# A change to a kernel

A Trainium2 kernel in raw Bass. Each change is traced through the code before it is run; then its result is given, and at the end why.

## The inputs

From the reference program:

~~~python
D_MODEL = 1024
BATCH = 1
SEQ = 1024
DEPTH = 2
DEC_BATCH = 8
DEC_SEQ = 1
PAST_LEN = 8192
PAGE_SIZE = 128
N_META = 16
CHUNK = 64
N_MIXERS = 2
N_GLA_LAYERS = (DEPTH + 1) // 2
N_SSD_LAYERS = DEPTH // 2
NORM_EPS = 1e-6
GLA_HEADS = 4
GLA_DK = D_MODEL // 2
GLA_DV = D_MODEL
GLA_HK = GLA_DK // GLA_HEADS
GLA_HV = GLA_DV // GLA_HEADS
GLA_RANK = 16
GLA_TAU = 16.0
GLA_IN = 2 * GLA_DK + 2 * GLA_DV + GLA_RANK
SSD_EXPAND = 2
SSD_DINNER = SSD_EXPAND * D_MODEL
SSD_HEADDIM = 64
SSD_HEADS = SSD_DINNER // SSD_HEADDIM
SSD_GROUPS = 4
SSD_HPG = SSD_HEADS // SSD_GROUPS
SSD_STATE = 128
SSD_CONV = 4
SSD_CONV_DIM = SSD_DINNER + 2 * SSD_GROUPS * SSD_STATE
SSD_IN = SSD_DINNER + SSD_CONV_DIM + SSD_HEADS
kernel_name = "hybrid_gla_ssd_meta_decoder_step"
_drawn_inputs = setup_inputs
def setup_inputs(seed: int = 0) -> dict:
    key = jax.random.key(seed)
    ks = jax.random.split(key, 24)
    f32 = jnp.float32
    nrm = lambda k, shape, s: jax.random.normal(k, shape, f32) * s
    dt0 = jnp.exp(jax.random.uniform(ks[17], (N_SSD_LAYERS, SSD_HEADS), f32,
                                     np.log(1e-3).astype(np.float32), np.log(1e-1).astype(np.float32)))
    return {
        "x_prompt": nrm(ks[0], (BATCH, SEQ, D_MODEL), 1.0),
        "x_sample": nrm(ks[1], (DEC_BATCH, DEC_SEQ, D_MODEL), 1.0),
        "state_gla": nrm(ks[2], (N_GLA_LAYERS, DEC_BATCH, GLA_HEADS, GLA_HK, GLA_HV), 0.1),
        "state_ssm": nrm(ks[3], (N_SSD_LAYERS, DEC_BATCH, SSD_HEADS, SSD_HEADDIM, SSD_STATE), 0.1),
        "state_conv": nrm(ks[4], (N_SSD_LAYERS, DEC_BATCH, SSD_CONV - 1, SSD_CONV_DIM), 1.0),
        "meta_tokens": nrm(ks[5], (N_META, D_MODEL), 1.0),
        "pre_norm": 1.0 + nrm(ks[6], (DEPTH, D_MODEL), 0.02),
        "post_norm": 1.0 + nrm(ks[7], (DEPTH, D_MODEL), 0.02),
        "gla_w_in": nrm(ks[8], (N_GLA_LAYERS, D_MODEL, GLA_IN), D_MODEL ** -0.5),
        "gla_w_gate_up": nrm(ks[9], (N_GLA_LAYERS, GLA_RANK, GLA_DK), GLA_RANK ** -0.5),
        "gla_b_gate": nrm(ks[10], (N_GLA_LAYERS, GLA_DK), 0.1),
        "gla_w_norm": 1.0 + nrm(ks[11], (N_GLA_LAYERS, GLA_DV), 0.02),
        "gla_w_out": nrm(ks[12], (N_GLA_LAYERS, GLA_DV, D_MODEL), GLA_DV ** -0.5),
        "ssd_w_in": nrm(ks[13], (N_SSD_LAYERS, D_MODEL, SSD_IN), D_MODEL ** -0.5),
        "ssd_conv_w": nrm(ks[14], (N_SSD_LAYERS, SSD_CONV, SSD_CONV_DIM), SSD_CONV ** -0.5),
        "ssd_conv_b": nrm(ks[15], (N_SSD_LAYERS, SSD_CONV_DIM), 0.02),
        "ssd_dt_bias": dt0 + jnp.log(-jnp.expm1(-dt0)),
        "ssd_a_log": jnp.log(jax.random.uniform(ks[18], (N_SSD_LAYERS, SSD_HEADS), f32, 1.0, 16.0)),
        "ssd_d_skip": 1.0 + nrm(ks[19], (N_SSD_LAYERS, SSD_HEADS), 0.1),
        "ssd_w_norm": 1.0 + nrm(ks[20], (N_SSD_LAYERS, SSD_DINNER), 0.02),
        "ssd_w_out": nrm(ks[21], (N_SSD_LAYERS, SSD_DINNER, D_MODEL), SSD_DINNER ** -0.5),
    }
def setup_inputs(seed=0):
    import zlib
    import numpy as np
    out = dict(_drawn_inputs(seed))
    spreads = {}
    factors = {}
    for name, (base, spread) in spreads.items():
        noise = np.random.default_rng([zlib.crc32(name.encode()), seed]).standard_normal(out[name].shape)
        drawn = base * np.exp(spread * noise) if base else spread * noise
        out[name] = __import__('jax').numpy.asarray(drawn.astype(out[name].dtype))
    for name, factor in factors.items():
        out[name] = (out[name] * factor).astype(out[name].dtype)
    return out
~~~

## The kernel

This version passes the check below. Parts that the changes do not touch are left out, as marked.

~~~python
from contextlib import ExitStack
from dataclasses import dataclass
import concourse.bass as bass
from concourse import mybir
F32 = mybir.dt.float32
F32R = mybir.dt.float32r
I32 = mybir.dt.int32
ALU = mybir.AluOpType
ACT = mybir.ActivationFunctionType
P = 128
D = 1024
KT = D // P
NS = 8
NM = 16
SEQ = 1024
C0 = NS + NM
T = C0 + SEQ
STEPS = 1 + SEQ // P
EPS = 1e-6
U = 4
# ... lines 21 to 24 left out
SH = 32
# ... lines 26 to 36 left out
GROUP_STEPS = [list(range(5)), list(range(5, STEPS))]
# ... lines 38 to 41 left out
UNITS = [(L, G, u) for L in range(2) for G in range(2) for u in range(U)]
EVENTS = [(u, s) for G in range(2) for u in range(U) for s in GROUP_STEPS[G]]
def step_cols(s):
    return (0, C0) if s == 0 else (C0 + P * (s - 1), P)
def group_of(s):
    return 0 if s < 5 else 1
def ev(u, s):
    return 5 * u + s if s < 5 else 5 * U + 4 * u + s - 5
# ... lines 50 to 70 left out
class Plan:
# ... lines 72 to 75 left out
        for L, G, u in UNITS:
# ... lines 77 to 85 left out
        self.at = (0, 0)
        self.fill_in(self.skeleton())
    def unit(self, L, G, u):
# ... lines 89 to 93 left out
        if u == 0:
            steps, b = GROUP_STEPS[G], len(pieces)
# ... lines 96 to 116 left out
        if L == 0:
# ... lines 118 to 120 left out
            for j in range(TILES[0]):
                tile(j, "gated" if j >= 4 else "plain")
                if u == 0 and j < U:
                    for g in groups:
                        pieces.append(Piece("head", L, G, u, j, g))
        else:
            for j in range(TILES[1]):
                tile(j, "conv" if j < 6 else "gated")
                if u == 0 and j == 2:
                    pieces.append(Piece("sizes", L, G, u, -1, 0))
                    if G == 0:
                        pieces.append(Piece("columns", L, G, u, -1, 0))
                if G == 1 and j >= 7:
                    pieces.append(Piece("tail", L, G, u, j - 7, 0))
    def before(self, i, tasks):
        self.early.setdefault(max(i, 0), []).extend(tasks)
    def skeleton(self):
        tasks = []
        def stage(L, name, e, first_only=False):
# ... lines 140 to 146 stand in the diff
                    if s == GROUP_STEPS[group_of(s)][0]:
                        tasks.append(("mark", k))
                    tasks.append(("load", L, u, s))
                    if (L, u, s) == (1, U - 1, GROUP_STEPS[1][2]):
                        tasks.extend(("r_in", L, q) for q in GROUP_STEPS[1])
                else:
                    tasks.append((name, L, u, s))
        gla = [("distance", 1), ("keys", 0), ("levels", 0), ("decay", 1), ("turn", -1), ("fill", 0.5), ("load", 2),
               ("fill", 0.5), ("samples", 0.4), ("state", 0), ("fill", 0.5), ("attend", 0), ("scale", 1),
               ("products", -1), ("weight", 0, 0), ("values", 1), ("square", 0), ("r_add", -2), ("r_in", -1),
               ("fill", 0.5), ("lows",), ("fill", 0.5), ("weight", 1, 0), ("r_square", -1), ("r_out", -2),
               ("fill", 0.5), ("lows",)]
        ssd = [("decay_first", 1), ("samples", 0.8), ("decay_last", 1), ("scan", 0), ("fill", 0.5), ("lows",),
               ("weight", 3, 1), ("fill", 0.5), ("gates", 0), ("load", 2), ("lows",), ("fill", 0.3), ("norm", 0),
               ("inputs", 1), ("products_late", -1), ("weight", 0, 0), ("fill", 0.5), ("lows",), ("fill", 0.5),
               ("products_first", -1), ("turn", 0), ("square", 0), ("weight", 1, 0), ("r_add", -2), ("r_in", -1),
               ("fill", 0.3), ("lows",), ("weight", 2, 0), ("fill", 0.3), ("r_square", -1), ("r_out", -2), ("fill", 0.3)]
        start = [(0, ("load", 0)), (0, ("load", 1)), (0, ("values", 0)), (0, ("distance", 0)), (0, ("decay", 0)),
                 (0, ("scale", 0))]
        between = [(0, ("turn", 0)), ("fill", 0.5), (0, ("products", 0)), (1, ("load", 0)), (1, ("load", 1)),
                   (0, ("r_add", -1)), (0, ("r_out", -1)), (0, ("r_in", 0)), ("fill", 0.8), (0, ("r_square", 0)),
                   (1, ("decay", 0)), ("fill", 0.5), (1, ("inputs", 0)), ("fill", 0.8), (0, ("r_add", 0)),
                   (0, ("r_out", 0)), ("fill", 0.7)]
        end = [(1, ("products", 0)), (1, ("r_add", -1)), (1, ("r_out", -1)), (1, ("r_in", 0)), (1, ("r_square", 0)),
               (1, ("r_add", 0)), (1, ("r_out", 0))]
# ... lines 172 to 179 left out
        for L, steps in enumerate((gla, ssd)):
            for e, (u, s) in enumerate(EVENTS):
                G = group_of(s)
                group = GROUP_STEPS[G]
                share = 0.4 if s == 0 else 1.0
                for name, *at in steps:
                    if name == "fill":
                        tasks.append(("fill", at[0] * share))
                    elif name == "samples":
                        if s == 0:
                            if L == 1:
                                tasks.append(("meta", u))
# ... lines 192 to 212 left out
                if L == 1 and ((G, u, s) == (0, U - 1, 2) or (G == 1 and u < U - 1 and s == group[0])):
# ... lines 214 to 267 left out
        self.at = (i, p + 1) if p + 1 < piece.parts else (i + 1, 0)
# ... lines 269 to 281 left out
    def fill_in(self, tasks):
        marks = [i for i, t in enumerate(tasks) if t[0] == "mark"]
        assert [tasks[i][1] for i in marks] == list(range(len(UNITS)))
        for i, task in enumerate(tasks):
            if task[0] == "mark":
                self.pieces_to(self.goal(task[1]))
                if task[1] + 1 < len(UNITS):
                    end = marks[task[1] + 1]
                    room = sum(t[1] for t in tasks[i:end] if t[0] == "fill")
                    base = self.spent(self.at)
                    rate = (self.goal(task[1] + 1) - base) / room
                    filled = 0.0
                else:
                    rate = 0.0
            elif task[0] == "fill":
                if rate:
                    filled += task[1]
                    self.pieces_to(base + rate * filled)
            elif task[0] == "weight":
                self.high(("out", task[1]))
            elif task[0] == "lows":
                self.low_now()
            else:
                self.order.append(task)
def hybrid_kernel(nc, x_prompt, x_sample, state_gla, state_ssm, state_conv, meta_tokens, pre_norm,
                  post_norm, gla_w_in, gla_w_gate_up, gla_b_gate, gla_w_norm, gla_w_out, ssd_w_in,
                  ssd_conv_w, ssd_conv_b, ssd_dt_bias, ssd_a_log, ssd_d_skip, ssd_w_norm, ssd_w_out,
# ... lines 309 to 315 stand in the diff
             w_in=(gla_w_in[0], ssd_w_in[0]), w_out=(gla_w_out[0], ssd_w_out[0]), w_up=gla_w_gate_up[0],
             state_gla=state_gla, gla_prompt=gla_prompt, gla_sample=gla_sample, state_ssm=state_ssm,
             ssm_prompt=ssm_prompt, ssm_sample=ssm_sample, state_conv=state_conv, conv_prompt=conv_prompt,
             conv_sample=conv_sample, gla_w_norm=gla_w_norm, ssd_w_norm=ssd_w_norm, gla_b_gate=gla_b_gate,
             conv_w=ssd_conv_w, conv_b=ssd_conv_b, dt_bias=ssd_dt_bias, a_log=ssd_a_log, d_skip=ssd_d_skip)
    plan = Plan()
    with ExitStack() as top:
        def holder(stack, prefix):
            def sb(name, shape, dt=F32):
                return stack.enter_context(nc.sbuf_tensor(prefix + name, shape, dt))
            return sb
        sb = holder(top, "")
        m = {}
        with ExitStack() as ctx:
            m["last_rows"] = holder(ctx, "")("last_rows", [P, len(GROUP_STEPS[1]), D])
        m["h"] = sb("h", [P, 2, KT, GROUP_LEN[0]], F32R)
        m["y"] = sb("y_acc", [P, STEPS, D])
        m["w"] = sb("w", [P, 2, 2, KT, P], F32R)
        m["raw"] = sb("w_raw", [P, 2, D])
        m["ident"] = sb("ident", [P, P])
        m["tri"] = sb("tri", [P, P])
        m["tri0"] = sb("tri0", [C0, C0])
        m["ones"] = sb("ones", [P, P])
        m["power"] = sb("power", [P, 1])
# ... lines 340 to 346 stand in the diff
        m["pre"], m["cu"], m["th"] = sb("before_conv", [P, 2, 515]), sb("conv", [P, 2, 512]), sb("stage", [P, RING, 512])
        m["ctail"], m["cvp"], m["cvo"] = sb("conv_tail", [P, 24, 3]), sb("conv_cols", [P, 24, 11]), sb("conv_rows", [11, 2, 256])
        m["S"] = sb("states", [P, 1024])
        for name, shape in (("dt", [P, STEPS, SH]), ("ac", [P, STEPS, SH]), ("cols", [P, 16, 2, NS]),
                            ("dskip", [P, SH]), ("sc", [P, 24, 3, NS]), ("bias", [SH, 1]), ("alog", [SH, 1]),
                            ("aexp", [SH, 1]), ("sample_sizes", [SH, 2, NS])):
            m[name] = sb("t_" + name, shape)
        m["banks"] = [top.enter_context(nc.psum_tensor(f"bank{i}", [P, 512], F32)) for i in range(8)]
        with ExitStack() as ctx:
            g = Gla.memory(holder(ctx, "g_"))
        with ExitStack() as ctx:
            s = Ssd.memory(holder(ctx, "s_"))
        m["wo"] = (g["wo"], s["wo"])
        sem = nc.alloc_semaphore
        with nc.cleanup_on_exit():
            W = Weights(m, d, sem, plan)
            rows = Rows(m, d, sem, plan)
# ... lines 364 to 369 left out
            W.piece_done, W.handed = pieces.done, gla.handed
            rows.added_to, rows.old_turned = (gla.added, ssd.added), pieces.old_turned
            rows.h_free = pieces.all_done
# ... lines 373 to 375 left out
def program(block, plan, W, rows, gates, sizes, consts, pieces, layers):
# ... lines 377 to 379 left out
    def _(sp):
        first = [task for task in order if task[0] == "n_in"][:len(GROUP_STEPS[0])]
        for task in first:
            rows.load_norm(sp, task[1], task[2])
        W.load(sp, 0)
        W.load(sp, 1)
        consts.load(sp)
        gates.load(sp)
        sizes.load(sp)
        for task in order:
            name, *at = task
            if name == "wload":
                if at[0] < len(plan.weights):
                    W.load(sp, *at)
            elif name == "store":
                pieces.store(sp, *at)
            elif name == "load":
                layers[at[0]].load(sp, *at[1:])
# ... lines 398 to 405 stand in the diff
            elif name == "park":
                ssd.park(sp, *at)
            elif name == "unpark":
                ssd.unpark(sp, *at)
        gla.all_saved(sp)
        pieces.all_stored(sp)
        rows.all_stored(sp)
        sizes.all_moved(sp)
    @block.gpsimd
    def _(pool):
        consts.prepare(pool)
        rows.prepare(pool)
        for task in order:
            name, *at = task
            if name == "piece" and at == [10, 0]:
                gla.prepare(pool)
                gla.first_samples(pool)
            elif name == "sample":
                layers[at[0]].pool_sample(pool, *at[1:])
            elif name == "n_square":
# ... lines 426 to 431 stand in the diff
                ssd.pool_keep(pool, *at)
            elif name == "decay" and at == [1, 0, 0]:
                ssd.prepare(pool)
                ssd.first_samples(pool)
        gla.samples_out(pool)
        ssd.samples_out(pool)
    @block.scalar
    def _(act):
        for task in order:
            name, *at = task
            if name == "high":
                W.high(act, *at)
            elif name == "evac":
                pieces.act_evac(act, *at)
            elif name == "finish":
                pieces.act_finish(act, *at)
            elif name == "store":
# ... lines 449 to 472 left out
    def _(dve):
        gla.clear(dve)
        for task in order:
# ... lines 476 to 486 left out
            elif name == "r_add":
                rows.add(dve, *at)
# ... lines 489 to 510 left out
            elif name == "meta":
# ... lines 512 to 517 left out
    def _(pe):
        consts.wait_made(pe)
        for task in order:
# ... lines 521 to 539 left out
            elif name == "meta":
# ... lines 541 to 549 left out
class Constants:
    def __init__(self, m, d, sem):
        self.m = m
        self.rows = m["S"][0:24, :].rearrange("p (i c) -> p i c", i=8)
# ... lines 554 to 556 left out
        self.parts = [(src.rearrange("(a p) -> a p", p=P), n) for src, n in parts]
    def load(self, sp):
        for i, (src, n) in enumerate(self.parts):
            sp.dma_start(self.rows[0:n, i, :], src).then_inc(self.loaded, 16)
    def prepare(self, pool):
# ... lines 562 to 565 left out
        pool.affine_select(out=ident[:, :], in_=ident[:, :], compare_op=ALU.not_equal, fill=1.0,
                           base=0, pattern=[[-1, P]], channel_multiplier=1).then_inc(made, 1)
        pool.affine_select(out=tri[:, :], in_=tri[:, :], compare_op=ALU.is_ge, fill=0.0,
                           base=0, pattern=[[1, P]], channel_multiplier=-1).then_inc(made, 1)
# ... lines 570 to 575 left out
    def pe_turn(self, pe, bank):
        pe.wait_ge(self.loaded, 16 * len(self.parts))
        for i, (_, n) in enumerate(self.parts):
# ... lines 579 to 588 left out
class Weights:
# ... lines 590 to 599 left out
        L, G, u, j = self.plan.tiles[w]
# ... lines 601 to 612 left out
    def load(self, sp, i):
# ... lines 614 to 616 left out
        if kind == "in":
            L, G, u, j = self.plan.tiles[w]
            src = self.d["w_in"][L].rearrange("(k p) f -> p k f", p=P)
            if j == TILES[L]:
                n, c = (GR, GLA_COLS["g"]) if L == 0 else (SH, SSD_COLS["dt"])
                sp.dma_start(self.raw(i)[:, :, 0:n], src[:, :, c:c + n]).then_inc(self.raw_in[i % 2], 16)
                sp.dma_start(self.raw(i)[:, :, n:P], src[:, :, n:P]).then_inc(self.raw_in[i % 2], 16)
            else:
                c = self.column(w)
                sp.dma_start(self.raw(i), src[:, :, c:c + P]).then_inc(self.raw_in[i % 2], 16)
# ... lines 627 to 635 left out
    def out_products(self, pe, L, u, s, half, yt, bank):
        G, wo, tiles, n = group_of(s), self.m["wo"][L], WOUT[L], step_cols(s)[1]
        for k in range(tiles):
            if half == 0 and s == GROUP_STEPS[G][0]:
# ... lines 640 to 645 left out
        L, G, u, k = w
        t = u * WOUT[L] + k + (16 if L == 0 else 0)
        return self.m["wn"][:, t:t + 1]
    def high(self, act, i):
# ... lines 650 to 655 left out
        else:
            L, G, u, k = w
            if (G, u) != (0, 0):
                act.wait_ge(self.out_done[L], 2 * ev(u, GROUP_STEPS[G][0]))
# ... lines 660 to 668 left out
        else:
            dve.scalar_tensor_tensor(out=self.part(i, 1), in0=self.raw(i), scalar=self.norm_column(w), in1=hi,
                                     op0=ALU.mult, op1=ALU.subtract).then_inc(self.w_lo, 1)
class Rows:
    RUNS = {("n", 0, 0): 0, ("n", 0, 1): 0, ("r", 0, 0): 1, ("n", 1, 0): 2, ("r", 0, 1): 3, ("n", 1, 1): 4,
            ("r", 1, 0): 5, ("r", 1, 1): 5}
    def __init__(self, m, d, sem, plan):
        self.m, self.d = m, d
        self.jobs = {}
        for task in plan.order:
            if task[0] in ("n_square", "r_square"):
                self.jobs[(task[0][0], *task[1:])] = len(self.jobs)
        self.squares, n = {}, 0
        for task in plan.order:
            if task[0] in ("n_square", "r_square"):
                n += 2
                self.squares[(task[0][0], *task[1:])] = n
            elif task[0] == "square":
# ... lines 687 to 702 stand in the diff
                  5: (self.n_scaled, 18)}
        if run:
            sp.wait_ge(*scaled[run])
        src = self.d["pre" if kind == "n" else "post"][L:L + 1, :]
        sp.dma_start(self.m["pw"][:, :], src.to_broadcast([P, D])).then_inc(self.pw_in, 16)
    def load_norm(self, sp, L, s):
# ... lines 709 to 717 stand in the diff
            copies = [(0, d["xp"][0, P * (s - 1):P * s, :])]
        if L == 0 and G == 1 and first:
            self.old_turned(sp)
        for p0, src in copies:
            sp.dma_start(self.m["y"][p0:p0 + src.shape[0], s, :], src).then_inc(self.n_in[s % 5], 16)
# ... lines 723 to 764 stand in the diff
        pool.wait_ge(self.ready, 2)
    def square(self, act, job):
        kind, L, s = job
        n, m, j = step_cols(s)[1], self.m, self.jobs[job]
        if kind == "n":
            act.wait_ge(self.n_in[s % 5], self.arrived(L, s))
        for half in range(2):
            if kind == "r":
                act.wait_ge(self.added_to[L], 2 * ev(U - 1, s) + half + 1)
            before = self.squares[job] - 2 + half
            if before:
                act.wait_ge(self.squared, before)
            act.activation(m["junk"][0:n, :], m["y"][0:n, s, 512 * half:512 * half + 512], ACT.Square,
                           accum_out=m["stats"][0:n, half, j:j + 1]).then_inc(self.squared, 1)
    def root(self, pool, job):
        n, st, j = step_cols(job[2])[1], self.m["stats"], self.jobs[job]
        pool.wait_ge(self.squared, self.squares[job])
        pool.tensor_tensor(st[0:n, 2, j:j + 1], st[0:n, 0, j:j + 1], st[0:n, 1, j:j + 1],
                           ALU.add).then_inc(self.meant, 1)
        pool.wait_ge(self.meant, 2 * j + 1)
        pool.tensor_scalar(st[0:n, 2, j:j + 1], st[0:n, 2, j:j + 1], 1.0 / D, EPS, ALU.mult,
                           ALU.add).then_inc(self.meant, 1)
        pool.wait_ge(self.meant, 2 * j + 2)
        pool.tensor_tensor(st[0:n, 3, j:j + 1], st[0:n, 2, j:j + 1], self.m["power"][0:n, :],
                           ALU.pow).then_inc(self.rooted, 1)
    def rstd(self, job):
        j = self.jobs[job]
        return self.m["stats"][0:step_cols(job[2])[1], 3, j:j + 1]
    def scale(self, dve, L, s):
        n, job, row = step_cols(s)[1], ("n", L, s), self.m["y"][:, s, :]
        dve.wait_ge(self.pw_in, 16 * (self.RUNS[("n", L, group_of(s))] + 1))
        dve.wait_ge(self.rooted, self.jobs[job] + 1)
        dve.scalar_tensor_tensor(out=row[0:n, :], in0=row[0:n, :], scalar=self.rstd(job), in1=self.m["pw"][0:n, :],
                                 op0=ALU.mult, op1=ALU.mult).then_inc(self.n_scaled, 1)
    def add(self, dve, L, s):
        n, job, row, j = step_cols(s)[1], ("r", L, s), self.m["y"][:, s, :], L * STEPS + s
        dve.wait_ge(self.pw_in, 16 * (self.RUNS[("r", L, group_of(s))] + 1))
# ... lines 802 to 813 stand in the diff
        for a in range(4):
            f = (4 * half + a) * P
            last = pe.transpose(bank[:, a * n:a * n + n], self.m["y"][0:n, s, f:f + P], self.m["ident"][0:n, 0:n])
        return last
    def columns(self, s, half, part):
        c, n = step_cols(s)
        c -= GROUP_COL[group_of(s)]
        return self.m["h"][:, part, 4 * half:4 * half + 4, c:c + n]
class Gates:
    def __init__(self, m, d, sem, up):
        self.m, self.d, self.up = m, d, up
        (self.up_in, self.absd, self.exped, self.logged, self.summed, self.scanned) = (
            sem("gate_" + x) for x in ("up_in", "absd", "exped", "logged", "summed", "scanned"))
        self.stored = [sem(f"gate_stored{i}") for i in range(2)]
    def room(self, G):
        q, n = GROUP_STEPS[G], GROUP_LEN[G]
        room = self.m["y"][:, q[0]:q[-1] + 1, :].rearrange("p s d -> p (s d)")
# ... lines 831 to 837 left out
    def count(self, G, u, g):
        return 2 * u + g + 1 if G == 0 else 2 * U + u + 1
# ... lines 840 to 847 left out
    def act_head(self, act, G, u, g, bank):
        if u >= 2:
            act.wait_ge(self.scanned, U * G + u - 1)
# ... lines 851 to 853 left out
    def dve_head(self, dve, G, u, g, bank):
# ... lines 855 to 858 left out
        return dve.tensor_scalar(t2[:, self.span(G, g)], bank[:, 0:CGS[g][1]], self.m["bg"][:, u:u + 1], 0.0,
                                 ALU.add, ALU.min)
    def act_log(self, act, G, u):
# ... lines 862 to 864 left out
        act.wait_ge(self.exped, U * G + u + 1)
        act.activation(t1, t1, ACT.Ln, bias=1.0).then_inc(self.logged, 1)
    def dve_sum(self, dve, G, u):
        t1, t2 = (x[u % 2] for x in self.room(G)[0:2])
        i = U * G + u + 1
# ... lines 870 to 874 left out
        for s in GROUP_STEPS[G]:
            a, n = step_cols(s)
            a -= GROUP_COL[G]
            a, n = (NS, NM) if s == 0 else (a, n)
            last = dve.tensor_tensor_scan(t2[:, a:a + n], self.m["ones"][:, 0:n], t1[:, a:a + n], 0.0, ALU.mult,
                                          ALU.add)
        last.then_inc(self.scanned, 1)
    def store(self, sp, G, u):
        sp.wait_ge(self.scanned, U * G + u + 1)
        c, n = GROUP_COL[G], GROUP_LEN[G]
        sp.dma_start(self.d["gq"][u, 2 * P:3 * P, c:c + n], self.room(G)[1][u % 2]).then_inc(self.stored[u % 2], 16)
class Sizes:
    def __init__(self, m, d, sem):
# ... lines 888 to 892 left out
        q = m["y"][:, GROUP_STEPS[1][0]:STEPS, :].rearrange("p s d -> p (s d)")
        self.old = q[0:3 * NS, 0:CONV]
    def room(self, G):
        q, n = GROUP_STEPS[G], GROUP_LEN[G]
        room = self.m["y"][:, q[0]:q[-1] + 1, :].rearrange("p s d -> p (s d)")
        return [room[0:SH, i * n:(i + 1) * n] for i in range(3)]
    def load(self, sp):
# ... lines 900 to 904 left out
        sp.dma_start(m["dskip"][:, :], d["d_skip"].to_broadcast([P, SH])).then_inc(self.small_in, 16)
# ... lines 906 to 920 left out
    def act_low(self, act, G, g, bank):
        if (G, g) == (0, 0):
            act.wait_ge(self.small_in, 48)
        act.activation(self.room(G)[0][:, self.span(G, g)], bank[0:SH, 0:CGS[g][1]], ACT.Abs,
                       bias=self.m["bias"][:, :]).then_inc(self.absd, 1)
    def dve_low(self, dve, G, g, bank):
        dve.wait_ge(self.absd, g + 1)
        return dve.tensor_scalar(self.room(G)[1][:, self.span(G, g)], bank[0:SH, 0:CGS[g][1]], self.m["bias"][:, :],
                                 0.0, ALU.add, ALU.max)
# ... lines 930 to 937 left out
    def dve_sum(self, dve, G):
        t1, t2, ac = self.room(G)
        dve.wait_ge(self.logged, G + 1)
        dve.tensor_tensor(t2, t2, t1, ALU.add).then_inc(self.dt_done, 1)
# ... lines 942 to 947 left out
        for s in GROUP_STEPS[G]:
            a, n = step_cols(s)
            a -= GROUP_COL[G]
            a, n = (NS, NM) if s == 0 else (a, n)
            last = dve.tensor_tensor_scan(ac[:, a:a + n], self.m["ones"][0:SH, 0:n], t1[:, a:a + n], 0.0, ALU.mult,
                                          ALU.add)
        last.then_inc(self.scanned, 1)
    def act_samples(self, act, G):
        act.wait_ge(self.scanned, G + 1)
        if G == 0:
            both = self.m["sample_sizes"]
            act.activation(both[:, 0, :], self.room(G)[2][:, 0:NS], ACT.Exp).then_inc(self.ea_done, 1)
            act.activation(both[:, 1, :], self.room(G)[1][:, 0:NS], ACT.Copy).then_inc(self.ea_done, 1)
    def store(self, sp, G):
        sp.wait_ge(self.scanned, G + 1)
        c, n = GROUP_COL[G], GROUP_LEN[G]
        sp.dma_start(self.d["acd"][:, c:c + n], self.room(G)[2]).then_inc(self.stored, 16)
    def pe_turn(self, pe, G, bank):
# ... lines 966 to 969 left out
        q = GROUP_STEPS[G]
        for i, s in enumerate(q):
            c, n = step_cols(s)
            c -= GROUP_COL[G]
            pe.transpose(bank[0:n, i * SH:(i + 1) * SH], t2[:, c:c + n], ident[0:SH, 0:SH])
            last = pe.transpose(bank[0:n, 160 + i * SH:160 + (i + 1) * SH], ac[:, c:c + n], ident[0:SH, 0:SH])
        return last
    def pe_columns(self, pe, bank):
        pe.wait_ge(self.ea_done, 2)
        both = self.m["sample_sizes"][:, :, :].rearrange("p i b -> p (i b)")
        for h in range(SH):
            a, rows = h // 2, slice(HD * (h % 2), HD * (h % 2) + HD)
            last = pe.matmul(bank[rows, 2 * NS * a:2 * NS * (a + 1)],
                             self.m["ident"][0:SH, h:h + 1].to_broadcast([SH, HD]), both, start=True, stop=True)
# ... lines 984 to 986 left out
    def act_keep(self, act, G, bank):
        q = GROUP_STEPS[G]
        rows = ((slice(0, 1), C0), (slice(1, len(q)), P)) if G == 0 else ((slice(0, len(q)), P),)
        for steps, n in rows:
            for name, at in (("dt", 0), ("ac", 160)):
                view = bank[0:n, at:at + 160].rearrange("p (s h) -> p s h", h=SH)[:, steps, :]
# ... lines 993 to 995 left out
class Pieces:
    def __init__(self, m, d, sem, plan, W, rows, gates, sizes, consts):
        self.m, self.d, self.plan, self.W, self.rows, self.gates, self.sizes = m, d, plan, W, rows, gates, sizes
# ... lines 999 to 1001 left out
        self.done, self.tanhed, self.convolved, self.silued, self.packed, self.n_high = (
            sem("piece_" + x) for x in ("done", "tanhed", "convolved", "silued", "packed", "n_high"))
# ... lines 1004 to 1040 left out
    def wait_free(self, engine, i):
        engine.wait_ge(self.free[i % 3], i // 3 + 1)
    def wait_slot(self, engine, i):
        q = self.stage[i]
        if q >= RING:
            engine.wait_ge(self.stored[q % RING], 16 * (q // RING))
    def wait_finished(self, engine, i):
        if self.list[i].kind == "conv":
            engine.wait_ge(self.silued, self.conv[i] + 1)
        else:
            self.wait_free(engine, i)
# ... lines 1052 to 1055 left out
    def all_done(self, engine):
        engine.wait_ge(self.done, len(self.list))
    def all_free(self, engine):
        for i in range(len(self.list) - 3, len(self.list)):
            self.wait_free(engine, i)
    def old_turned(self, engine):
        for i in self.olds:
            self.wait_free(engine, i)
# ... lines 1064 to 1067 left out
    def pe_piece(self, pe, i, part):
# ... lines 1069 to 1101 left out
        last.then_inc(self.done, 1)
# ... lines 1103 to 1115 left out
    def act_evac(self, act, i):
        p, bank, m = self.list[i], self.bank(i), self.m
        n = CGS[p.g][1]
        act.wait_ge(self.done, i + 1)
# ... lines 1120 to 1162 left out
    def dve_drain(self, dve, i):
# ... lines 1164 to 1174 left out
        elif p.kind == "gated":
            dve.wait_ge(self.tanhed, self.tanhs[i])
            self.wait_slot(dve, i)
            dve.scalar_tensor_tensor(out=self.slot(i)[:, 0:n], in0=self.work(i)[:, 0:n], scalar=1.0, in1=bank[:, 0:n],
                                     op0=ALU.add, op1=ALU.mult).then_inc(self.free[i % 3], 1)
        elif p.kind == "conv":
# ... lines 1181 to 1187 left out
            def tap(k):
                return dve.scalar_tensor_tensor(out=u[:, off:n], in0=x[:, k:k + w], scalar=cw[:, k, a:a + 1],
                                                in1=u[:, off:n], op0=ALU.mult, op1=ALU.add)
# ... lines 1191 to 1197 left out
            if p.g == 0:
                self.mark(dve.tensor_tensor(u[:, 0:NS], u[:, 0:NS], m["sc"][:, a, 0, :], ALU.add))
# ... lines 1200 to 1224 left out
        elif p.kind in ("head", "low") and p.g == GROUP_CGS[p.G][-1]:
# ... lines 1226 to 1232 left out
    def old_products(self, dve, i):
# ... lines 1234 to 1240 left out
        for k in (1, 2):
            dve.wait_ge(self.chain, last)
            last = self.mark(dve.tensor_tensor(sc[:, :, 0, :], sc[:, :, 0, :], sc[:, :, k, :], ALU.add))
    def consts_kept(self, engine):
        for i, p in enumerate(self.list):
            if p.kind == "consts":
                self.wait_free(engine, i)
    def dve_finish(self, dve, i):
        p = self.list[i]
        n = CGS[p.g][1]
        if p.kind == "conv":
            dve.wait_ge(self.tanhed, self.tanhs[i])
            dve.scalar_tensor_tensor(out=self.slot(i)[:, 0:n], in0=self.slot(i)[:, 0:n], scalar=1.0,
                                     in1=self.work(i)[:, 0:n], op0=ALU.add, op1=ALU.mult).then_inc(self.silued, 1)
    def store(self, sp, i):
# ... lines 1256 to 1269 left out
        elif i in self.stage:
            self.wait_finished(sp, i)
            c, n = CGS[p.g]
            if p.L == 0:
                row = (0, 1, 3, 4, 5, 6)[p.j]
                dst = d["gq"][p.u, row * P:(row + 1) * P, c:c + n]
            else:
                dst = d["sq"][p.u, p.j * P:(p.j + 1) * P, c:c + n]
            sp.dma_start(dst, self.slot(i)[:, 0:n]).then_inc(self.stored[self.stage[i] % RING], 16)
# ... lines 1279 to 1281 left out
class Gla:
    @staticmethod
    def memory(sb):
        return dict(
            wo=sb("w_out", [P, 2, 2, D], F32R), up=sb("gate_up", [GR, U * HK]), mask=sb("lmask", [P, 7, P]),
# ... lines 1287 to 1295 left out
    def __init__(self, m, d, sem, mem, W, gates, pieces):
        self.m, self.d, self.W, self.gates, self.pieces, self.rows = m, d, W, gates, pieces, pieces.rows
        self.t = mem
        self.TA, self.TB, L0, L1, self.O = m["banks"][3:8]
        self.L = (L0, L1)
        self.S = m["S"][:, :].rearrange("p (u v) -> p u v", u=U)
# ... lines 1302 to 1315 left out
    def handed(self, engine):
        engine.wait_ge(self.added, 2 * len(EVENTS))
        self.samples_out(engine)
    def load(self, sp, u, s):
        e, (c, n) = ev(u, s), step_cols(s)
        G = group_of(s)
        if s == GROUP_STEPS[G][0]:
# ... lines 1323 to 1329 left out
        sp.dma_start(self.tokens(u, s), self.d["gq"][u, :, c:c + n].rearrange("(t p) c -> p t c", p=P)).then_inc(
            self.ck_in[e % 2], 16)
    def store_state(self, sp, u, s):
        if s == STEPS - 1:
            sp.wait_ge(self.s_new, ev(u, s) + 1)
            sp.dma_start(self.d["gla_prompt"][0, 0, u], self.S[:, u, :]).then_inc(self.s_saved, 16)
    def all_saved(self, sp):
        sp.wait_ge(self.s_saved, 16 * U)
    def prepare(self, pool):
# ... lines 1339 to 1354 left out
        for v, h, off in views:
            pool.affine_select(out=v, in_=v, compare_op=ALU.is_ge, fill=0.0, base=-off,
                               pattern=[[-2 * h, v.shape[1]], [0, h]],
# ... lines 1358 to 1360 left out
        for v, h, off in views:
            pool.affine_select(out=v, in_=v, compare_op=ALU.is_ge, fill=0.0, base=off + h - 1,
                               pattern=[[2 * h, v.shape[1]], [0, h]],
                               channel_multiplier=-1).then_inc(consts, 1)
        n += len(views)
        pool.affine_select(out=rowsel[:, NS:NS + 1], in_=rowsel[:, NS:NS + 1], compare_op=ALU.is_ge,
                           fill=0.0, base=-NS, pattern=[[0, 1]], channel_multiplier=1).then_inc(consts, 1)
        n += 1
        pool.wait_ge(consts, n)
        pool.tensor_tensor(mask[:, 0, :], mask[:, 0, :], mask[:, 1, :], ALU.add).then_inc(consts, 1)
        assert n + 1 == self.CONSTS
    def states(self, out, i):
        u, b = divmod(i, 4)
# ... lines 1374 to 1382 left out
    def pool_sample(self, pool, u, i):
# ... lines 1384 to 1386 left out
        if i + SAMPLES - 1 < 4 * U:
            self.load_sample(pool, i + SAMPLES - 1)
    def samples_out(self, pool):
        for i in range(SAMPLES):
            pool.wait_ge(self.ss_out[i], 16 * ((4 * U + SAMPLES - 1 - i) // SAMPLES))
    def root(self, pool, u, s):
# ... lines 1393 to 1397 left out
        pool.tensor_scalar(t["omean"][0:n, q], t["osum"][0:n, q], 1.0 / HV, EPS, ALU.mult,
                           ALU.add).then_inc(self.meant, 1)
# ... lines 1400 to 1402 left out
    def dve_distance(self, dve, u, s):
# ... lines 1404 to 1416 left out
        for li, h in enumerate(sizes):
            v = b.rearrange("p (b w) -> p b w", w=2 * h)
            dve.tensor_tensor(E[:, li, off:n].rearrange("p (b w) -> p b w", w=2 * h), v,
                              v[:, :, h - 1:h].to_broadcast([P, v.shape[1], 2 * h]), ALU.subtract)
# ... lines 1421 to 1504 left out
        x, E, L = self.tokens(u, s), t["E"][:, e % 2, :, :], self.L
# ... lines 1506 to 1524 left out
    def dve_levels(self, dve, u, s):
# ... lines 1526 to 1530 left out
        part = sum(len(gla_masks(q)) for _, q in EVENTS[:e])
# ... lines 1532 to 1569 left out
    def dve_sample(self, dve, u, i):
# ... lines 1571 to 1573 left out
        for b in range(2):
            c = 2 * (i % 4) + b
            dve.scalar_tensor_tensor(out=t["ss"][:, i % SAMPLES, b, :], in0=t["ss"][:, i % SAMPLES, b, :],
                                     scalar=t["eb"][:, e % 2, c:c + 1], in1=self.L[i % 2][:, b * HV:(b + 1) * HV],
                                     op0=ALU.mult, op1=ALU.add).then_inc(self.ss_new, 1)
    def pe_state(self, pe, u, s):
# ... lines 1580 to 1583 left out
        else:
            self.output_free(pe, e)
            pe.wait_ge(self.k_turned, sum(1 for _, q in EVENTS[:e + 1] if q))
# ... lines 1587 to 1589 left out
    def dve_state(self, dve, u, s):
# ... lines 1591 to 1595 left out
        else:
            dve.scalar_tensor_tensor(out=S, in0=S, scalar=t["eb"][:, e % 2, n - 1:n], in1=self.TB[:, P:P + HV],
                                     op0=ALU.mult, op1=ALU.add).then_inc(self.s_new, 1)
# ... lines 1599 to 1615 left out
        before = self.rows.squares[("square", 0, u, s)] - 1
# ... lines 1617 to 1651 left out
    def act_products(self, act, u, s):
        t, e, n = self.t, ev(u, s), step_cols(s)[1]
        if s in (0, 5):
            for i in range(2):
                act.wait_ge(self.gates.stored[i], 16 * 2 * (group_of(s) + 1))
# ... lines 1657 to 1678 left out
def add_products(dve, y, bank, rstd):
    return dve.scalar_tensor_tensor(out=y, in0=bank, scalar=rstd, in1=y, op0=ALU.mult, op1=ALU.add)
class Ssd:
    @staticmethod
    def memory(sb):
        return dict(
            wo=sb("w_out", [P, 4, 2, D], F32R), ck=sb("chunk", [P, 2, 6, P]), zc=sb("z", [P, 2, 4, P]),
            acb=sb("decay", [P, 2, HPG, P]), el=sb("e_last", [P, 2, HPG]), wl=sb("w_last", [P, 2, HPG]),
            ea=sb("e_sum", [P, 2, HPG]), bt=sb("b_turned", [P, P]), cbm=sb("cb", [P, P]), xdt=sb("xdt", [P, 512]),
            xw=sb("xw", [P, 512]), y=sb("ys", [P, 512]), ythi=sb("yt_hi", [P, 4, P], F32R),
# ... lines 1689 to 1692 left out
        self.m, self.d, self.W, self.sizes, self.pieces, self.rows, self.gla = m, d, W, sizes, pieces, pieces.rows, gla
# ... lines 1694 to 1722 left out
    def load(self, sp, u, s):
        t, d, e, (c, n) = self.t, self.d, ev(u, s), step_cols(s)
        G = group_of(s)
        if s == GROUP_STEPS[G][0]:
# ... lines 1727 to 1735 left out
        sp.dma_start(self.tokens(u, s), d["sq"][u, 0:6 * P, c:c + n].rearrange("(t p) c -> p t c", p=P)).then_inc(
            self.ck_in[e % 2], 16)
        sp.dma_start(self.decay(u, s), d["acd"][HPG * u:HPG * u + HPG, c:c + n].unsqueeze(0).to_broadcast(
# ... lines 1739 to 1741 left out
        sp.dma_start(t["zc"][:, e % 2, :, 0:n], d["sq"][u, 6 * P:10 * P, c:c + n].rearrange(
# ... lines 1743 to 1752 left out
    def prepare(self, pool):
        self.gla.handed(pool)
        row = self.t["meta_row"]
        pool.memset(row[:, :], 1.0).then_inc(self.consts, 1)
        pool.memset(self.t["yc"][:, :, :], 0.0).then_inc(self.consts, 1)
        pool.wait_ge(self.consts, 2)
        pool.affine_select(out=row[:, :], in_=row[:, :], compare_op=ALU.is_ge, fill=0.0, base=-NS,
# ... lines 1760 to 1762 left out
    def load_sample(self, pool, i):
        u, b = divmod(i, NS)
# ... lines 1765 to 1771 left out
    def pool_sample(self, pool, u, b):
# ... lines 1773 to 1776 left out
        if i + SAMPLES - 1 < NS * U:
            self.load_sample(pool, i + SAMPLES - 1)
    def samples_out(self, pool):
        for i in range(SAMPLES):
            pool.wait_ge(self.ss_out[i], 16 * ((NS * U + SAMPLES - 1 - i) // SAMPLES))
        pool.wait_ge(self.s_saved, 16 * U)
    def root(self, pool, u, s):
# ... lines 1784 to 1788 left out
        pool.tensor_scalar(t["ymean"][0:n, q], t["ysum"][0:n, q], 1.0 / 512, 4 * EPS, ALU.mult,
                           ALU.add).then_inc(self.meant, 1)
# ... lines 1791 to 1799 left out
        L, ac = self.decay(u, s), self.m["ac"]
# ... lines 1801 to 1845 left out
        L, x = self.decay(u, s), self.tokens(u, s)
# ... lines 1847 to 1873 left out
    def spread_four(self, pe, u, b0, bank_b, bank_c):
        x = self.tokens(u, 0)
        for row, bank in ((4, bank_b), (5, bank_c)):
            for i in range(4):
                last = pe.matmul(bank[:, i * P:(i + 1) * P], x[:, row, b0 + i:b0 + i + 1].to_broadcast([P, P]),
# ... lines 1879 to 1898 left out
    def dve_sample(self, dve, u, b):
# ... lines 1900 to 1905 left out
        for j in range(4):
            last = dve.scalar_tensor_tensor(out=st[:, j, :], in0=B, scalar=xdc[:, j, b:b + 1], in1=st[:, j, :],
                                            op0=ALU.mult, op1=ALU.add)
        last.then_inc(self.ss_new, 1)
    def dve_answer(self, dve, u, b):
# ... lines 1911 to 1919 left out
        for j in range(4):
            last = dve.tensor_tensor_reduce(out=y[:, j * P:(j + 1) * P], in0=st[:, j, :], in1=C, scale=1.0, scalar=0.0,
                                            op0=ALU.mult, op1=ALU.add, accum_out=self.t["yc"][:, j, b:b + 1])
# ... lines 1923 to 1939 left out
    def dve_meta(self, dve, u):
# ... lines 1941 to 1944 left out
        elif u == 0:
            dve.wait_ge(self.gla.s_saved, 16 * U)
        dve.tensor_copy(self.S[:, u % 2, :], self.SU[:, :]).then_inc(self.s_new, 1)
    def pe_scan(self, pe, u, s):
        t, e, n = self.t, ev(u, s), step_cols(s)[1]
        x, G = self.tokens(u, s), self.decay(u, s)
        if s:
            self.banks_free(pe, e)
            if s == GROUP_STEPS[1][0]:
# ... lines 1954 to 1961 left out
        if s == GROUP_STEPS[1][0] and u:
# ... lines 1963 to 1967 left out
    def dve_scan(self, dve, u, s):
# ... lines 1969 to 1982 left out
        if s:
# ... lines 1984 to 1987 left out
            dve.tensor_tensor(S, S, self.SU[:, :], ALU.add).then_inc(self.s_new, 1)
# ... lines 1989 to 1995 left out
        own = dve.tensor_tensor(y[0:n, :], y[0:n, :], self.Y[0][0:n, :], ALU.add)
        if s:
            self.link(dve, own)
            dve.wait_ge(self.chain, from_state)
            dve.tensor_tensor(y[0:n, :], y[0:n, :], xw[0:n, :], ALU.add).then_inc(self.y_summed, 1)
        else:
            self.mark(own)
    def last_unit(self, u, s):
        return (group_of(s), u) == (1, U - 1)
# ... lines 2005 to 2024 left out
    def dve_gate(self, dve, u, s):
        e, n, y = ev(u, s), step_cols(s)[1], self.t["y"]
        if s == 0:
            dve.wait_ge(self.inter, e + 1)
            dve.wait_ge(self.chain, self.links)
            dve.tensor_tensor(y[0:n, :], y[0:n, :], self.Y[1][0:n, :], ALU.add).then_inc(self.y_summed, 1)
# ... lines 2031 to 2038 left out
        before = self.rows.squares[("square", 1, u, s)] - 1
# ... lines 2040 to 2073 left out
    def act_products(self, act, u, s):
        t, e, n = self.t, ev(u, s), step_cols(s)[1]
        if s in (0, 5):
            act.wait_ge(self.sizes.stored, 16 * (group_of(s) + 1))
# ... lines 2078 to 2093 left out
    def kept(self, u):
        return self.X if u == U - 1 else self.Y[0]
    def pe_keep(self, pe, u):
        e = ev(u, STEPS - 1)
        pe.wait_ge(self.s_new, e + 1)
        pe.wait_ge(self.skipped, e + 1)
        if u < U - 1:
# ... lines 2101 to 2106 left out
    def act_keep(self, act, u):
        act.wait_ge(self.s_turned, u + 1)
        for i in range(SAMPLES):
            act.wait_ge(self.ss_out[i], 16 * ((NS * U + SAMPLES - 1 - i) // SAMPLES))
# ... lines 2111 to 2115 left out
_OUTS = [(1, SEQ, D), (NS, 1, D), (1, 1, U, HK, HV), (1, 1, SH, HD, P), (1, 1, 3, CONV),
         (1, NS, U, HK, HV), (1, NS, SH, HD, P), (1, NS, 3, CONV)]
def kernel(**inputs):
# ... lines 2119 to 2124 left out
    for name in _INS:
        a = _np.ascontiguousarray(inputs[name])
        arrays[f"in_{name}_dram"] = a
        args.append(nc.dram_tensor(f"in_{name}_dram", a.shape, _mybir.dt.from_np(a.dtype), kind="ExternalInput").ap())
    for i, shape in enumerate(_OUTS):
        args.append(nc.dram_tensor(f"out_{i}_dram", shape, _mybir.dt.float32, kind="ExternalOutput").ap())
# ... lines 2131 to 2133 left out
~~~

## The check

Each version is built for the chip and then run in the instruction-level simulator with its race detector on. The run must end, and the outputs must be finite and agree with the reference within bounds. A version can fail by a data race, a semaphore race, a deadlock, NaN or inf, wrong values, a read of memory that it has not written, or a refusal by the build. The simulator fills memory that was never written with NaN and refuses most reads of bytes that still belong to an earlier tile. The race detector takes semaphore waits and drains, with what follows from them, as order. Queue order serves between TensorE's matmuls and transposes, except in the row-tile case below; on another engine it does not order a compute instruction's write after an earlier compute instruction's read, whatever the distance. It also counts as data races, when nothing orders them, two engines on one PSUM bank and 32-partition quadrant, reads included; two matmuls from different row tiles of one tiling mode into one bank and quadrant; and two Pool instructions in which different Q7 cores both read or both write the same 16 partitions, the cores being counted from each operand's start partition. A wait on an engine's compute instruction covers its earlier compute instructions. Most reads of SBUF or PSUM bytes last written under another tensor's name are refused, padding included.

## Change 1, to the kernel above

~~~diff
--- before.py
+++ after.py
@@ -140,7 +140,7 @@
             if 0 <= e < len(EVENTS):
                 u, s = EVENTS[e]
                 if name.startswith("r_"):
-                    if u == U - 1 and not (name == "r_in" and L == 1 and s in GROUP_STEPS[1]):
+                    if u == U - 1 and not (name == "r_in" and L == 1):
                         tasks.append((name, L, s))
                 elif name == "load":
                     k = UNITS.index((L, group_of(s), u))
@@ -309,7 +309,7 @@
                   y_prompt, y_sample, gla_prompt, ssm_prompt, conv_prompt, gla_sample, ssm_sample,
                   conv_sample):
     d = {}
-    for name, shape in (("gq", [U, 7 * P, T]), ("sq", [U, 10 * P, T]), ("acd", [SH, T]), ("x1", [T, D]),
+    for name, shape in (("gq", [U, 7 * P, T]), ("sq", [U, 10 * P, T]), ("acd", [SH, T]), ("meta_rows", [NM, D]),
                         ("parked", [U, P, 512])):
         d[name] = nc.dram_tensor(f"kept_{name}", shape, F32, kind="Internal").ap()
     d.update(xp=x_prompt, xs=x_sample, meta=meta_tokens, pre=pre_norm, post=post_norm, yp=y_prompt, ys=y_sample,
@@ -340,7 +340,6 @@
         m["wn"] = sb("wn", [P, 24])
         m["bg"] = sb("bg", [P, U])
         m["cw"] = sb("cw", [P, 5, 24])
-        m["rows"] = sb("x_rows", [P, 2, D])
         m["pw"] = sb("norm_weight", [P, D])
         m["junk"] = sb("squares", [P, 512])
         m["stats"] = sb("stats", [P, 4, 4 * STEPS])
@@ -398,8 +397,10 @@
             elif name == "n_in" and task not in first:
                 rows.load_norm(sp, *at)
             elif name == "r_in":
-                rows.load_residual(sp, *at)
-            elif name == "r_out":
+                rows.first_rows(sp, *at) if at[0] == 0 else rows.load_residual(sp, *at)
+            elif name == "r_add" and at[1] in (0, 5):
+                rows.weight_run(sp, "r", at[0], group_of(at[1]))
+            elif name == "r_out" and rows.added_here(*at):
                 rows.store(sp, *at)
             elif name == "turn" and at[0] == 0:
                 gla.store_state(sp, *at[1:])
@@ -426,6 +427,8 @@
                 rows.root(pool, ("n", *at))
             elif name == "r_square":
                 rows.root(pool, ("r", *at))
+            elif name == "r_out" and not rows.added_here(*at):
+                rows.accumulate(pool, *at)
             elif name == "square":
                 layers[at[0]].root(pool, *at[1:])
             elif name == "keep":
@@ -687,16 +690,24 @@
                 n += 1
                 self.squares[task] = n
         self.n_in = [sem(f"n_in{i}") for i in range(5)]
-        self.r_in = [sem(f"r_in{i}") for i in range(2)]
+        self.r_in, self.base = sem("r_in"), [sem(f"r_base{i}") for i in range(2)]
         self.x1_out = [sem(f"x1_out{i}") for i in range(2)]
         self.y_out = [sem(f"y_out{i}") for i in range(2)]
         (self.ready, self.pw_in, self.squared, self.meant, self.rooted, self.n_scaled, self.r_scaled,
          self.r_added) = (sem("row_" + x) for x in ("ready", "pw_in", "squared", "meant", "rooted",
                                                     "n_scaled", "r_scaled", "r_added"))
-    def place(self, j):
-        if j < 2 * STEPS - len(GROUP_STEPS[1]):
-            return self.m["rows"][:, j % 2, :]
-        return self.m["last_rows"][:, j - 2 * STEPS + len(GROUP_STEPS[1]), :]
+    def added_here(self, L, s):
+        return (L, group_of(s)) == (1, 1)
+    def place(self, s):
+        return self.m["last_rows"][:, s - GROUP_STEPS[1][0], :]
+    def stream(self, L, s):
+        d = self.d
+        if s:
+            return [(0, d["yp"][0, P * (s - 1):P * s, :])]
+        return [(0, d["ys"][:, 0, :]), (NS, d["meta_rows"])][0:2 - L]
+    def wait_layer(self, engine, L, s):
+        done, row0 = (self.x1_out, 1) if L == 0 else (self.y_out, 0)
+        engine.wait_ge(done[s % 2], 16 * (s // 2 + 1 + (row0 if s % 2 == 0 else 0)))
     def weight_run(self, sp, kind, L, G):
         run = self.RUNS[(kind, L, G)]
         scaled = {1: (self.n_scaled, 9), 2: (self.r_scaled, 5), 3: (self.n_scaled, 14), 4: (self.r_scaled, 9),
@@ -709,9 +720,8 @@
         d, G, (c, n) = self.d, group_of(s), step_cols(s)
         first = s == GROUP_STEPS[G][0]
         if L == 1:
-            sp.wait_ge(self.r_added, s + 1)
-            sp.wait_ge(self.x1_out[s % 2], 16 * (s // 2 + 1))
-            copies = [(0, d["x1"][c:c + n, :])]
+            self.wait_layer(sp, 0, s)
+            copies = self.stream(0, s)
         elif s == 0:
             copies = [(0, d["xs"][:, 0, :]), (NS, d["meta"])]
         else:
@@ -723,42 +733,33 @@
         if first and (L, G) != (0, 1):
             self.weight_run(sp, "n", L, G)
     def arrived(self, L, s):
-        both = 2 if s % 5 < 4 else 1
+        both = (2 if s % 5 < 4 else 1) + (1 if s % 5 == 0 else 0)
         return 16 * (both * L + (2 if s >= 5 else 1) + (1 if s % 5 == 0 else 0))
+    def first_rows(self, sp, L, s):
+        d = self.d
+        copies = [d["xp"][0, P * (s - 1):P * s, :]] if s else [d["xs"][:, 0, :], d["meta"]]
+        for (_, dst), src in zip(self.stream(L, s), copies):
+            sp.dma_start(dst, src).then_inc(self.base[s % 2], 16)
     def load_residual(self, sp, L, s):
-        d, (c, n) = self.d, step_cols(s)
-        j = L * STEPS + s
-        if s == 0 or (L, s) == (0, 5):
-            self.weight_run(sp, "r", L, group_of(s))
-        if (L, group_of(s)) == (1, 1):
-            self.h_free(sp)
-        elif j >= 2:
-            pL, ps = divmod(j - 2, STEPS)
-            out = (self.x1_out if pL == 0 else self.y_out)[ps % 2]
-            sp.wait_ge(out, 16 * (ps // 2 + 1))
-        if L == 1:
-            copies = [(0, d["x1"][c:c + n, :])]
-        elif s == 0:
-            copies = [(0, d["xs"][:, 0, :]), (NS, d["meta"])]
+        self.h_free(sp)
+        self.wait_layer(sp, 0, s)
+        sp.dma_start(self.place(s), self.stream(L, s)[0][1]).then_inc(self.r_in, 16)
+    def accumulate(self, pool, L, s):
+        pool.wait_ge(self.r_scaled, L * STEPS + s + 1)
+        if L == 0:
+            pool.wait_ge(self.base[s % 2], 16 * (s // 2 + 1 + (1 if s % 2 == 0 else 0)))
         else:
-            copies = [(0, d["xp"][0, P * (s - 1):P * s, :])]
-        for p0, src in copies:
-            sp.dma_start(self.place(j)[p0:p0 + src.shape[0], :], src).then_inc(self.r_in[j % 2], 16)
+            self.wait_layer(pool, 0, s)
+        for p0, dst in self.stream(L, s):
+            pool.dma_start(dst, self.m["y"][p0:p0 + dst.shape[0], s, :], accum_op=ALU.add).then_inc(
+                (self.x1_out if L == 0 else self.y_out)[s % 2], 16)
     def store(self, sp, L, s):
-        d, (c, n) = self.d, step_cols(s)
-        j = L * STEPS + s
-        sp.wait_ge(self.r_added, j + 1)
-        if L == 0:
-            dst, out = d["x1"][c:c + n, :], self.x1_out
-        elif s == 0:
-            n, dst, out = NS, d["ys"][:, 0, :], self.y_out
-        else:
-            dst, out = d["yp"][0, P * (s - 1):P * s, :], self.y_out
-        sp.dma_start(dst, self.place(j)[0:n, :]).then_inc(out[s % 2], 16)
+        sp.wait_ge(self.r_added, s - GROUP_STEPS[1][0] + 1)
+        sp.dma_start(self.stream(L, s)[0][1], self.place(s)).then_inc(self.y_out[s % 2], 16)
     def all_stored(self, sp):
         for i in range(2):
-            sp.wait_ge(self.x1_out[i], 16 * ((STEPS + 1 - i) // 2))
-            sp.wait_ge(self.y_out[i], 16 * ((STEPS + 1 - i) // 2))
+            self.wait_layer(sp, 0, STEPS - 1 - i)
+            self.wait_layer(sp, 1, STEPS - 1 - i)
     def prepare(self, pool):
         pool.memset(self.m["power"][:, :], -0.5).then_inc(self.ready, 1)
         pool.memset(self.m["ones"][:, :], 1.0).then_inc(self.ready, 1)
@@ -802,12 +803,11 @@
         dve.wait_ge(self.rooted, self.jobs[job] + 1)
         dve.scalar_tensor_tensor(out=row[0:n, :], in0=row[0:n, :], scalar=self.rstd(job), in1=self.m["pw"][0:n, :],
                                  op0=ALU.mult, op1=ALU.mult).then_inc(self.r_scaled, 1)
-        dve.wait_ge(self.r_scaled, j + 1)
-        dve.wait_ge(self.r_in[j % 2], self.residual_in(j))
-        x = self.place(j)[0:n, :]
-        dve.tensor_tensor(x, x, row[0:n, :], ALU.add).then_inc(self.r_added, 1)
-    def residual_in(self, j):
-        return 16 * (j // 2 + 1 + (1 if j % 2 == 0 else 0))
+        if self.added_here(L, s):
+            dve.wait_ge(self.r_scaled, j + 1)
+            dve.wait_ge(self.r_in, 16 * (s - GROUP_STEPS[1][0] + 1))
+            x = self.place(s)
+            dve.tensor_tensor(x, x, row, ALU.add).then_inc(self.r_added, 1)
     def pe_turn(self, pe, L, s, half, bank):
         n = step_cols(s)[1]
         pe.wait_ge(self.n_scaled, L * STEPS + s + 1)
~~~

### Trace

1. The hunks in order.
- `stage`: `r_in` tasks of layer 1 are no longer made at their stage. The extension at the load of `(1, U - 1, GROUP_STEPS[1][2])` still makes four, for s = 5..8.
- DRAM: `x1` goes; `meta_rows` [16, 1024] comes.
- SBUF: `m["rows"]` goes, 8 KiB per partition.
- SP: `r_in` runs `first_rows` (L = 0) or `load_residual` (L = 1). `r_add` with s in (0, 5) runs `weight_run`. `r_out` stores only where `added_here`, which is L = 1, s >= 5.
- Pool: every other `r_out` runs `accumulate`.
- `Rows`: `r_in` becomes one semaphore; `base[2]`, `stream` and `wait_layer` are new.
- `load_norm` reads `stream(0, s)`; `arrived` changes.
- `add`: the DVE addition into `last_rows` remains for L = 1, s >= 5 only.

2. Are the `n_in` counts right with two copies for (1, 0)? Semaphore 0 carries s = 0 and s = 5. L = 0 gives 2 then 1 DMAs; `arrived` gives 16·2 = 32 and 16·3 = 48. L = 1 gives 2 more, 80: 16·(3 + 1 + 1) = 80. Then s = 5: 16·(3 + 2 + 1) = 96, six DMAs. Semaphore 4 has s = 4 only: 16 and 32. Semaphore 1 at (1, 1): 16·(2 + 1) = 48, the third. The formula matches.

3. `wait_layer` counts. `x1_out[0]` gets two DMAs at s = 0, then one each at 2, 4, 6, 8. The wait for s = 0 is 16·(0 + 1 + 1) = 32, for s = 8 it is 16·6 = 96, and six DMAs exist. `x1_out[1]` for s = 7: 64, four DMAs. `y_out[0]` has one DMA at s = 0 because `[0:2 - L]` drops `meta_rows`; s = 8 waits for 80, five DMAs. `base[0]` at s = 0 waits for 32, two copies. Totals close, and `all_stored` uses s = 8 and 7.

4. New operands. `accumulate` is a Pool DMA from SBUF to DRAM with `accum_op`; the Trainium skill's DMA page ties accumulation during a DMA to the GpSimd path, so the issuer is right. `y[8:24, 0, :]` against `meta_rows` [16, 1024] fits. The destination bytes are first written by `first_rows`, and the `base` wait precedes the first addition. Layer 1 waits for `wait_layer(pool, 0, s)` before adding on the same rows, as the same page demands of accumulating DMAs.

5. Is the y row overwritten while `accumulate` still reads it? `load_norm(1, s)` writes `y[:, s, :]` after `self.wait_layer(sp, 0, s)`, and that count comes from the DMA which read the row. Closed by that line. In the other direction the accumulate waits for `r_scaled >= L * STEPS + s + 1`, the DVE write of the row.

6. Rows of `yp` in DRAM for L = 1, s >= 5: `load_residual` reads after `wait_layer(0, s)`, `store` writes after `r_added`, which itself waited for `r_in`. The norm load's read also precedes: its data goes through `n_in`, the squares and `n_scaled` before the products which lead to `r_scaled`. That order is sound. `last_rows` shares space with what is allocated after its stack closes, and `self.h_free(sp)` still stands first.

7. Can shared counts be met by mixed increments? The four `r_in` loads are issued together and the first DVE wait is for 16. Likewise `accumulate` for s = 1 and s = 3 both add to `x1_out[1]`; the old slot reuse wait, `sp.wait_ge(out, ...)`, which separated j − 2 from j, is gone. The DMA page warns that with two DMAs in flight on one semaphore an intermediate multiple of 16 does not prove the earlier has landed. This is a possible semaphore fault. Against its being reported: the former code also sent j = 14 and j = 16 onto `r_in[0]` with nothing between them and passed, so the detector may count one queue's increments in order. It stays open as a second candidate.

8. Now `weight_run` at `r_add`. Before, it ran for kind "r" under `if s == 0 or (L, s) == (0, 5)`: three runs, (0,0), (0,1) and (1,0). Now the condition is `at[1] in (0, 5)` with no condition on the layer, so it also runs for (1, 5). Is that task in the order? `stage` drops only `r_in` for L = 1; `("r_add", 1, 5)` is made at u = U − 1, s = 5, event 32, while the ssd loop is at event 34. So SP makes a fourth "r" call.

9. What does the fourth call do? `RUNS[("r", 1, 1)]` is 5, as is `RUNS[("r", 1, 0)]`. `weight_run` has no test for a run already loaded: it waits for `scaled[5] = (self.n_scaled, 18)`, which was already met by the call for (1, 0), and issues `sp.dma_start(self.m["pw"][:, :], ...)`. Loads of pw by count: n(0,0) 16, r(0,0) 32, n(1,0) 48, r(0,1) 64, n(1,1) 80, r(1,0) 96, and now r(1,1) 112.

10. Who reads `pw` then? DVE `add(1, 5)` waits for `pw_in >= 16 * (5 + 1) = 96`, the sixth load, met long before; `rooted` concerns the Pool root. Then `scalar_tensor_tensor` reads `self.m["pw"][0:n, :]`. No wait for 112 exists: 96 is the largest that `scale` or `add` forms. So the seventh DMA's write does not precede the read by any semaphore.

11. Could the read precede the write? SP would have to wait for `r_scaled >= 15` before issuing; the call waits only for `n_scaled >= 18`, and the `r_added` wait in `store` comes at `r_out`, after `r_add` of the same step. The reads of (1, 6), (1, 7) and (1, 8) follow with the same bound 96, and nothing on DVE looks at the seventh load. The earlier reads of (1, 0..4) lie at events 17 to 21, and later SP waits, partly left out, may cover them; (1, 5) needs no such help to conflict. The bytes written are the same `post` row, so the values would not change, but the accesses are a DMA write and a DVE read of one [128, 1024] area with nothing between.

12. Deadlock from the moved call? For (0, 0), SP waits for `n_scaled` 9 at `r_add` instead of earlier at `r_in`, a later place on SP; DVE `add(0, 0)` waits for 32, which that call gives. For (0, 5) the wait is `n_scaled` 14, also later than before. The Pool accumulates need `r_scaled` and, in layer 0, `base`, in layer 1 `x1_out` from Pool's own DMAs, all earlier in task order. No cycle shows in the printed lines; parts of the order are left out.

13. Weighing. Counts, operands and DRAM ordering hold. The repeated `weight_run` for (1, 5) writes `pw` beside the DVE reads of (1, 5) to (1, 8), unordered on every schedule. The shared `x1_out` and `r_in` counts are a less certain semaphore fault. The forecast is a data race on `norm_weight`.

Verdict before the run: it fails with a data race (chance of passing: 7 in 100).

### Result

The version failed with a semaphore race.

~~~text
SemaphoreRace: SP (I-481) waits for semaphore $112 x1_out0 >= 32, which can be met by Pool (I-1725) (incremented it to 16), Pool (I-1726) (incremented it to 32) and also by Pool (I-1754) (incremented it to 48), Pool (I-1776) (incremented it to 64): on hardware the wait may pass after either.
~~~

## Trying a fix

Step 7's candidate: SP's `x1_out0 >= 32` for step 0 (I-1725, I-1726) is also met by steps 2 and 4 (I-1754, I-1776). Each `accumulate` must follow its semaphore's previous increment; `base` and `r_in` need like care. Steps 8 to 11's `pw` reload must go.

~~~diff
--- before.py
+++ after.py
@@ -399,5 +399,5 @@
             elif name == "r_in":
                 rows.first_rows(sp, *at) if at[0] == 0 else rows.load_residual(sp, *at)
-            elif name == "r_add" and at[1] in (0, 5):
+            elif name == "r_add" and (at[1] == 0 or at == [0, 5]):
                 rows.weight_run(sp, "r", at[0], group_of(at[1]))
             elif name == "r_out" and rows.added_here(*at):
@@ -739,4 +739,6 @@
         d = self.d
         copies = [d["xp"][0, P * (s - 1):P * s, :]] if s else [d["xs"][:, 0, :], d["meta"]]
+        if s > 1:
+            sp.wait_ge(self.base[s % 2], 16 * (s // 2 + (1 if s % 2 == 0 else 0)))
         for (_, dst), src in zip(self.stream(L, s), copies):
             sp.dma_start(dst, src).then_inc(self.base[s % 2], 16)
@@ -749,4 +751,6 @@
         if L == 0:
             pool.wait_ge(self.base[s % 2], 16 * (s // 2 + 1 + (1 if s % 2 == 0 else 0)))
+            if s > 1:
+                self.wait_layer(pool, 0, s - 2)
         else:
             self.wait_layer(pool, 0, s)
@@ -806,5 +810,5 @@
         if self.added_here(L, s):
             dve.wait_ge(self.r_scaled, j + 1)
-            dve.wait_ge(self.r_in, 16 * (s - GROUP_STEPS[1][0] + 1))
+            dve.wait_ge(self.r_in, 16 * len(GROUP_STEPS[1]))
             x = self.place(s)
             dve.tensor_tensor(x, x, row, ALU.add).then_inc(self.r_added, 1)
~~~

Pool waits for step s - 2 before it adds to `x1_out[s % 2]`, so every uncounted increment follows the counted ones. `base` gets the same order on SP, with 32 before step 2. DVE waits for all four `r_in` loads. `pw` ends at six loads, 96. The waits are on DMAs issued earlier by the same engine, so a cycle is unlikely; an ordering fault in left-out lines remains the main risk. Chance of passing: 82 in 100.

The patched version stopped with an error in the simulator.

~~~text
RuntimeError: Attempt to update semaphore #115 y_out1 but it's being used by a software dma
~~~

### A second try, on top of the first

The run shows no more of the first fault: the `x1_out0` message is gone, and another fault that it hid now stops the simulator. `y_out1` belongs to a software DMA when something else tries to update it. In `accumulate`, Pool's DMAs for layer 1 increment `y_out[s % 2]`, steps 1 and 3 the odd one. In `store`, SP's DMAs for steps 5 and 7 increment that same semaphore, and steps 6 and 8 do so on `y_out0`. The change set this off by moving only steps 0 to 4 to Pool. SP's stores need a semaphore of their own, and `all_stored` must wait for both: 48 and 32 on `y_out`, 64 on the new one. `x1_out` comes from Pool alone, and `base` and `r_in` from SP alone.

~~~diff
--- before.py
+++ after.py
@@ -694,4 +694,5 @@
         self.x1_out = [sem(f"x1_out{i}") for i in range(2)]
         self.y_out = [sem(f"y_out{i}") for i in range(2)]
+        self.last_out = sem("last_out")
         (self.ready, self.pw_in, self.squared, self.meant, self.rooted, self.n_scaled, self.r_scaled,
          self.r_added) = (sem("row_" + x) for x in ("ready", "pw_in", "squared", "meant", "rooted",
@@ -760,9 +761,10 @@
     def store(self, sp, L, s):
         sp.wait_ge(self.r_added, s - GROUP_STEPS[1][0] + 1)
-        sp.dma_start(self.stream(L, s)[0][1], self.place(s)).then_inc(self.y_out[s % 2], 16)
+        sp.dma_start(self.stream(L, s)[0][1], self.place(s)).then_inc(self.last_out, 16)
     def all_stored(self, sp):
         for i in range(2):
             self.wait_layer(sp, 0, STEPS - 1 - i)
-            self.wait_layer(sp, 1, STEPS - 1 - i)
+            self.wait_layer(sp, 1, len(GROUP_STEPS[0]) - 1 - i)
+        sp.wait_ge(self.last_out, 16 * len(GROUP_STEPS[1]))
     def prepare(self, pool):
         pool.memset(self.m["power"][:, :], -0.5).then_inc(self.ready, 1)
~~~

Each DMA semaphore of `Rows` now has one kind of issuer. `y_out[0]` ends at 48 after steps 0, 2 and 4, `y_out[1]` at 32 after 1 and 3, and `last_out` at 64 after four stores, exactly the counts awaited. All three waits count every increment, so none can be met early. One more semaphore is a small cost; a left-out line that reads `y_out` or a later fault remains possible. Chance of passing: 86 in 100.

The patched version passed the check.

The runs confirm the spacing on `x1_out` and the separate `last_out`; the patched version was not run on a chip. It cures both faults, and it adds waits: Pool waits for step s - 2, SP for `base`, DVE for all `r_in` loads. No run tested the `base`, `r_in` or `pw` hunks alone, so none shows that the check needs them. "Each `accumulate` must follow" holds for `x1_out` only, and there from one step to the next, where order after the waits would also do; `y_out` is awaited only in full. "Issued earlier by the same engine" excludes DVE, which awaits SP's loads.

## Why change 1 failed

An uncounted increment is safe if ordered after the wait or after the counted increments; the `accumulate` calls of steps 2 and 4 were ordered after neither. Before the change, `sp.wait_ge(out, ...)` gave that order, and SP alone incremented `y_out`.

The second fault is a refusal by the simulator: it takes no other update of a semaphore that a software DMA uses. No run shows what a chip does there.

A chip would be exposed to the first fault: `load_norm` may read rows before the addition lands and overwrite a `y` row still being read (not run).

The trace in hindsight. The forecast of a failure was right, but the kind it named, a data race on `norm_weight`, was not what the run reported. Step 7 reached the cause and then discounted it because `r_in[0]` in the former code also had two loads in flight; step 13 ranked it "less certain". Accepted SP loads on `r_in` do not clear Pool accumulates on `x1_out`. In the patched version DVE waits for all four `r_in` loads, so no intermediate count is awaited there.

The counts of step 3 are right, but it did not ask who issues them: in layer 1 Pool and SP shared `y_out`, the second fault. Step 5 took a matching count as proof of which DMA landed, and "that count comes from the DMA which read the row" fails at the wait in the message. Step 4 trusts the `base` wait in the same way, although `first_rows` held no wait between the copies on one `base` semaphore. So the statement in step 13 that "DRAM ordering" holds is false: `load_norm(1, 0)` may read its rows too early.

Steps 8 to 11 on the extra `weight_run` for (1, 5) stand from the code, though no run shows that race. In the patched version `(at[1] == 0 or at == [0, 5])` restores three calls.

To carry over. When a change drops a slot-reuse wait and moves stores to another queue, check, for each wait on an intermediate count, that every increment it does not count is ordered after the wait or after the increments it counts. Without that order a matching count does not identify which DMA landed. Check also that a semaphore of Pool's software DMAs has no other issuer.
